# A change to a kernel

A Trainium2 kernel in raw Bass. Each change is traced through the code before it is run; then its result is given, and at the end why.

## The inputs

From the reference program:

~~~python
D_MODEL = 1024
BATCH = 1
SEQ = 256
DEPTH = 2
N_MIXERS = 2
EPS = 1e-6
BLOCK = 128
RET_HEADS = D_MODEL // 256
RET_DK = 256
RET_DV = 2 * RET_DK
RET_QK = RET_HEADS * RET_DK
RET_V = RET_HEADS * RET_DV
RET_IN = 2 * RET_QK + 2 * RET_V
ROPE_BASE = 10000.0
SB_HEADS = D_MODEL // 64
SB_DH = 64
SB_IN = 3 * SB_HEADS * SB_DH
D_FF = 2816
CONV_W = 3
DEPTH_2 = 1
D_MIX = D_MODEL
D_MLSTM = D_MIX // 2
D_MOBA = D_MIX - D_MLSTM
MLSTM_HEADS = 4
MLSTM_HEAD_DIM = D_MLSTM // MLSTM_HEADS
MLSTM_CHUNK = 64
CONV_WIDTH = 4
MOBA_HEADS = 8
MOBA_HEAD_DIM = D_MOBA // MOBA_HEADS
MOBA_BLOCK = 256
MOBA_TOPK = 3
MOBA_Q_CHUNK = 32
N_GROUPS = 4
EXPERTS_PER_GROUP = 8
N_EXPERTS = N_GROUPS * EXPERTS_PER_GROUP
EXPERT_TOPK = 2
D_EXPERT = 512
MOE_ROW_BLOCK = 256
IN_COLS = 4 * D_MLSTM + 2 * MLSTM_HEADS + 3 * D_MOBA
_drawn_inputs = setup_inputs
def setup_inputs(seed=0):
    out = dict(first_inputs(seed))
    for name, value in second_inputs(seed + 1).items():
        if name != "x":
            out[name + "_2"] = value
    return out
def setup_inputs(seed=0):
    import zlib
    import numpy as np
    out = dict(_drawn_inputs(seed))
    spreads = {}
    factors = {'sb_norm': 3.939,
     'b_ada_2': 3.206,
     'g_norm1_2': 8.0,
     'b_conv_2': 128.002,
     'g_mlstm_head_2': 8.0,
     'g_norm2_2': 4.693,
     'b_router_group_2': 64.0,
     'b_router_expert_2': 8.0,
     'g_final_2': 20.82}
    for name, (base, spread) in spreads.items():
        noise = np.random.default_rng([zlib.crc32(name.encode()), seed]).standard_normal(out[name].shape)
        drawn = base * np.exp(spread * noise) if base else spread * noise
        out[name] = __import__('jax').numpy.asarray(drawn.astype(out[name].dtype))
    for name, factor in factors.items():
        out[name] = (out[name] * factor).astype(out[name].dtype)
    return out
~~~

## The kernel

This version passes the check below. Parts that the changes do not touch are left out, as marked.

~~~python
from contextlib import ExitStack
import numpy as np
import concourse.bass as bass
from concourse import mybir
P = 128
D = 1024
T = 256
NT = T // P
KD = D // P
C = 512
EPS = 1e-6
RH, RDK, RDV = 4, 256, 512
RV = RH * RDV
SH, SDH = 16, 64
FF = 2816
FP = FF // P
LH, LDH = 4, 128
MH, MDH = 8, 64
# ... lines 19 to 24 left out
TRI = 3 * P
# ... lines 26 to 28 left out
I32 = mybir.dt.int32
U32 = mybir.dt.uint32
ALU = mybir.AluOpType
ACT = mybir.ActivationFunctionType
# ... lines 33 to 39 stand in the diff
NCONST = _at
NKEPT = CONST["iota"][1]
SMALL = {}
_at = 0
for _name, _n in (("ret_norm", KD), ("sb_norm", KD), ("ffn_norm", 2 * KD), ("g1", KD), ("g2", KD), ("c", KD),
# ... lines 45 to 48 left out
NSMALL = _at
def shape_constants():
    i = np.arange(P)
    s, t = i[:, None], i[None, :]
    out = np.zeros((P, NCONST), np.float32)
    def put(name, value):
        a, b = CONST[name]
# ... lines 56 to 62 stand in the diff
    decay = np.zeros((P, RH, TRI))
    for h in range(RH):
        log_g = np.log(1.0 - 2.0 ** (-5.0 - h))
        diag = np.where(s <= t, np.exp((t - s) * log_g), 0.0)
        decay[:, h] = np.concatenate([diag, np.exp((t - s + P) * log_g), diag], 1) * RDK ** -0.5
# ... lines 68 to 74 left out
def rows(w):
    return w.rearrange("(k p) n -> p k n", p=P)
def weight_plan(A):
    units = []
    def wide(phase, slot, w, c0):
        units.append((phase, slot, [((0, KD), (0, C), rows(w)[:, :, c0:c0 + C])]))
# ... lines 81 to 91 left out
    for u in range(4):
        wide("ret_qk", u % 2, A["ret_w_in"][0], u * C)
    for u in range(8):
        wide("ret_vg", u % 2, A["ret_w_in"][0], (4 + u) * C)
    for u, s in enumerate((2, 0, 1, 2)):
# ... lines 97 to 106 stand in the diff
    ffn_down(1, (2, 0, 1, 2, 0, 1))
    gates = 4 * LH * LDH
    for c0, s in zip((0, C, gates + 8, gates + 8 + C, 2 * C, 3 * C, gates + 8 + 2 * C), (2, 0, 1, 2, 0, 1, 2)):
        wide("mix_in", s, A["w_in_2"][0], c0)
# ... lines 111 to 113 left out
class Link:
    def __init__(self, eng, sem):
        self.eng, self.sem, self.n, self.off = eng, sem, 0, None
    def __call__(self, ins):
        ins.then_inc(self.sem, 1)
        self.n += 1
        self.eng.wait_ge(self.sem, self.n if self.off is None else self.off + self.n)
    def enter(self, i, per):
        self.start, self.per, self.off = self.n, per, i * per
    def leave(self, trips):
        assert self.n - self.start == self.per, (self.n - self.start, self.per)
        self.n, self.off = self.start + trips * self.per, None
def build(nc, A, out):
    units = weight_plan(A)
# ... lines 128 to 130 left out
    halves, count, n_halves = {}, {}, 0
    for phase, ns in phases.items():
        tail = units[ns[-1]][2][0][1]
        halves[phase], count[phase] = n_halves, 2 * len(ns) - (1 if tail == 2 else 0)
        n_halves += count[phase]
    PROJECTIONS = ("ret_out", "down0", "sb_out", "down1", "mix_out")
    holder, before = [None] * 6, []
# ... lines 138 to 140 left out
    with ExitStack() as ctx:
        def sb(name, shape, dt=F32):
            return ctx.enter_context(nc.sbuf_tensor(name, shape, dt))
        names = set()
        def sem(name):
            assert name not in names
            names.add(name)
            return ctx.enter_context(nc.semaphore(name))
        ring = [sb(f"ring{s}", [P, KD * C]) for s in range(3)]
        x = sb("x", [P, NT, D])
        xn = sb("xn", [P, NT, D])
        hT = sb("hT", [P, KD, T])
        const = sb("const", [P, NKEPT])
        small = sb("small", [P, NSMALL])
        stat = sb("stat", [P, 64])
        credit = sb("credit", [P, 8])
# ... lines 157 to 162 left out
        with ExitStack() as moved:
            moved.enter_context(nc.sbuf_tensor("pad0", [P, 1152], F32))
            selT = moved.enter_context(nc.sbuf_tensor("selection_turned", [P, T], F32R))
# ... lines 166 to 171 stand in the diff
            hTl = split.enter_context(nc.sbuf_tensor("h_low", [P, KD, T], F32R))
            w_hi = [split.enter_context(nc.sbuf_tensor(f"w_high{i}", [P, KD, T], F32R)) for i in range(2)]
            w_lo = [split.enter_context(nc.sbuf_tensor(f"w_low{i}", [P, KD, T], F32R)) for i in range(2)]
        ring += [sb(f"ring{s}", [P, KD * C]) for s in range(3, 6)]
        wide = [r[:, :].rearrange("p (k n) -> p k n", k=KD) for r in ring]
        tall = [r[:, :].rearrange("p (k n) -> p k n", k=4) for r in ring]
        def carve(start, *dims):
            n = int(np.prod(dims))
            assert start + n <= ARENA, (start, dims)
            v = arena[:, start:start + n]
            if len(dims) == 2:
                v = v.rearrange("p (a b) -> p a b", a=dims[0])
            if len(dims) == 3:
                v = v.rearrange("p (a b c) -> p a b c", a=dims[0], b=dims[1])
            return v
        ps = ctx.enter_context(nc.psum_tensor("ps", [P, 8, C], F32))
        def k_(name):
            a, b = CONST[name]
            return const[:, a:b] if b <= NKEPT else arena[:, ARENA - NCONST + a:ARENA - NCONST + b]
# ... lines 191 to 197 stand in the diff
        tables_in = sem("tables_in")
        x_in, ident_in, const_in, small_in, row_in = [sem("x_in0"), sem("x_in1")], sem("ident_in"), sem("const_in"), sem("small_in"), sem("row_in")
        out_done, first_in, out_ready = sem("out_done"), sem("first_in"), sem("out_ready")
        x_new = sem("x_new")
        dve_chain, act_chain, over_chain = sem("dve_chain"), sem("act_chain"), sem("over_chain")
        norm_ss, norm_ms, norm_sd, norm_xn = sem("norm_ss"), sem("norm_ms"), sem("norm_sd"), sem("norm_xn")
        norm_tr, norm_ha, norm_hv = sem("norm_tr"), sem("norm_ha"), sem("norm_hv")
        norm_hi, norm_lo = sem("norm_high"), sem("norm_low")
        hi_done, lo_done, wide_mm = sem("hi_done"), sem("lo_done"), sem("wide_mm")
        src_hi, src_lo, tile0_mm = sem("src_high"), sem("src_low"), sem("tile0_mm")
# ... lines 208 to 302 left out
        def tiles_normed(pe, r, k):
            pe.wait_ge(norm_lo, 4 * N_TR[r] + k // 2 + 1)
# ... lines 305 to 330 left out
        def split_high(act, phase, h, i=None, per=0):
            n, m = phases[phase][h // 2], halves[phase] + h
            slot, off = units[n][1], (0 if i is None else i * (per // 4 * 16 * len(units[n][2])))
            if phase == "ret_qk" and h == 0:
                act.wait_ge(first_in, 16)
            else:
                act.wait_ge(ring_in[slot], off + arrivals(n))
            if m >= 2:
                act.wait_ge(wide_mm, (m - 1) if i is None else i * per + (m - 1))
            for raw, (hi,) in pieces(phase, slot, h, (w_hi[m % 2],)):
                nc.scalar.activation(hi, raw, ACT.Copy).then_inc(hi_done, 1)
        def split_low(dve, phase, h, i=None, per=0, eng=nc.vector):
            n, m = phases[phase][h // 2], halves[phase] + h
            slot = units[n][1]
            for c, (raw, (hi, lo)) in enumerate(pieces(phase, slot, h, (w_hi[m % 2], w_lo[m % 2]))):
                dve.wait_ge(hi_done, (2 * m + c + 1) if i is None else i * (2 * per) + (2 * m + c + 1))
                last = eng.tensor_tensor(lo, raw, hi.bitcast(F32), ALU.subtract)
            last.then_inc(lo_done, 1)
        def src_count(phase, h):
            return sum(count[p] for p in PROJECTIONS[:PROJECTIONS.index(phase)]) + h
        def src_high(act, phase, src, h, ready):
            act.wait_ge(*ready(h))
            ks = slice(2 * (h % 4), 2 * (h % 4) + 2)
            nc.scalar.activation(hTh[:, ks, :], src[:, 2 * h:2 * h + 2, :], ACT.Copy).then_inc(src_hi, 1)
        def src_low(dve, phase, src, h):
            dve.wait_ge(src_hi, src_count(phase, h) + 1)
            ks = slice(2 * (h % 4), 2 * (h % 4) + 2)
            nc.vector.tensor_tensor(hTl[:, ks, :], src[:, 2 * h:2 * h + 2, :], hTh[:, ks, :].bitcast(F32),
                                    ALU.subtract).then_inc(src_lo, 1)
        def project_act(act, phase, src, ready, done=0, between=None):
            n = count[phase]
            wide_done(act, halves[phase])
            for h in range(done, min(4, n)):
                src_high(act, phase, src, h, ready)
            for h in range(n):
                if h + 2 < n:
                    wide_done(act, halves[phase] + h + 1)
                    split_high(act, phase, h + 2)
                if h + 4 < n:
                    src_high(act, phase, src, h + 4, ready)
                if between is not None:
                    between(h)
        def project_dve(dve, phase, src, between=None, done=0):
            n = count[phase]
            for h in range(done, min(4, n)):
                src_low(dve, phase, src, h)
            for h in range(n):
                if h + 2 < n:
                    split_low(dve, phase, h + 2)
                if h + 4 < n:
                    src_low(dve, phase, src, h + 4)
                if between is not None:
                    between(h)
        def wide_done(eng, n, i=None, per=0):
            eng.wait_ge(wide_mm, n if i is None else i * per + n)
        def split_ready(pe, phase, h, i=None, per=0):
# ... lines 387 to 394 stand in the diff
                        tiles_normed(nc.tensor, r, k)
                    hi, lo = w_hi[buf][:, k, f * P:(f + 1) * P], w_lo[buf][:, k, f * P:(f + 1) * P]
                    nc.tensor.matmul(o, hi, hTh[:, k, :], start=(k == 0), stop=False)
# ... lines 398 to 413 stand in the diff
            for h in range(n):
                if between is not None:
                    between(h)
                buf = split_ready(pe, phase, h)
                pe.wait_ge(src_lo, src_count(phase, h) + 1)
                w = [b[:, :, :].rearrange("p k n -> p (k n)") for b in (w_hi[buf], w_lo[buf])]
                for t in range(NT):
                    for kc in range(2):
                        first, end = (h == 0 and kc == 0), (h == n - 1 and kc == 1)
                        hi, lo = (s[:, 2 * (h % 4) + kc, t * P:(t + 1) * P] for s in (hTh, hTl))
                        for a, b, c in ((hi, 0, 0), (hi, 1, 1), (lo, 0, 2)):
                            for half in range(2):
                                cols = slice(kc * D + half * C, kc * D + (half + 1) * C)
                                last = nc.tensor.matmul(ps[:, 4 + 2 * t + half, :], a, w[b][:, cols],
                                                        start=(first and c == 0), stop=(end and c == 2))
                    if h == n - 1 and t == 0:
                        last.then_inc(tile0_mm, 1)
                last.then_inc(wide_mm, 1)
# ... lines 432 to 460 left out
        r_s, r_d, r_o, r_sq, r_ms, r_sd, r_y, r_t, r_ta, r_tv = (
            sem("r_" + n) for n in ("scores", "decayed", "o", "squares", "means", "roots", "y", "turned",
# ... lines 463 to 466 left out
        ada_acc = carve(8704, 12 * C)
# ... lines 468 to 470 left out
        up_id, up_cv, up_free, up_si, up_h = (
            sem("up_" + n) for n in ("identity", "convolved", "free", "silu", "h"))
        ada_in = [sem("ada_in0"), sem("ada_in1")]
        perm_in = sem("perm_in")
# ... lines 475 to 496 stand in the diff
        om = carve(5128, NT, C)
        va = carve(6152, NT, C)
        hm = carve(7176, NT, C)
        mixT = xn[:, :, :].rearrange("p a (b t) -> p (a b) t", t=T)
# ... lines 501 to 577 left out
        def _(sp):
# ... lines 579 to 614 left out
            def last_downs(r):
                N = TILES * (r + 1) - 2
# ... lines 617 to 621 left out
                for e in range(2):
                    dst, src, done = expert_tile(N + e)
                    sp.dma_start(dst[:, 2:4, :], src[:, 2:4, :]).then_inc(done, 16)
            for N in range(NS):
# ... lines 626 to 632 left out
                dst, src, done = expert_tile(N)
# ... lines 634 to 653 left out
        def _(pool):
# ... lines 655 to 666 left out
            def ada_load(nb, kh):
                pool.dma_start(ada_w[kh], w_ada[:, 4 * kh:4 * kh + 4, bass.ds(nb * C, C)]).then_inc(ada_in[kh], 16)
            pool.wait_ge(wide_mm, 2)
# ... lines 670 to 672 left out
            with pool.Fori(1, NB) as nb:
                for kh in range(2):
                    pool.wait_ge(ada_used, nb * 2 + (kh - 1))
                    ada_load(nb, kh)
            pool.wait_ge(ada_used, 2 * NB)
            pool.wait_ge(ada_ms, 2)
            for m in range(4):
                pool.dma_start(modr[:, m * KD:(m + 1) * KD],
                               msum[32 * m:32 * m + 1, :].rearrange("a (p k) -> a p k", p=P)).then_inc(mods_in, 16)
# ... lines 682 to 701 stand in the diff
            pool.dma_start(bg[0:LH, 0:1], A["b_gates_2"][0:1, 0:LH].rearrange("a h -> h a")).then_inc(mix_small, 16)
            pool.dma_start(bg[0:LH, 1:2], A["b_gates_2"][0:1, LH:2 * LH].rearrange("a h -> h a")).then_inc(mix_small, 16)
            pool.dma_start(ghead, A["g_mlstm_head_2"][0:1, :].broadcast_to([P, C])).then_inc(mix_small, 16)
            pool.dma_start(sel4[0:LH, :, :].rearrange("p a b -> p (a b)"), A["sel4"]).then_inc(mix_small, 16)
# ... lines 706 to 708 left out
            pool.wait_ge(lo_done, halves["mix_out"])
# ... lines 710 to 712 left out
            pool.dma_start(wr[:, :, 0:NG], A["w_router_group_2"][0].rearrange("(p k) n -> p k n", p=P)).then_inc(r_in, 16)
            pool.dma_start(wr[:, :, NG:], A["w_router_expert_2"][0].rearrange("(p k) n -> p k n", p=P)).then_inc(r_in, 16)
# ... lines 715 to 717 left out
        def _(pe):
            pe.wait_ge(ident_in, 16)
            norm_pe(pe, 0)
            with pe.Fori(0, 2) as i:
                for h in range(4):
                    buf = split_ready(pe, "ret_qk", h, i, 4)
                    pe.wait_ge(rqk_free, i * 4 + (h + 1))
                    by_feature(h, buf, None if h else 0).then_inc(wide_mm, 1)
            with pe.Fori(0, 4) as i:
                for b in range(2):
                    pe.wait_ge(rvg_fa, i * 2 + (b + 1))
                    pe.wait_ge(rvg_fv, i * 2 + (b + 1))
                    for c in range(2):
                        buf = split_ready(pe, "ret_vg", 2 * b + c, i, 4)
# ... lines 732 to 782 left out
            def ffn(l):
                with pe.Fori(0, 5) as i:
                    for h in range(4):
                        buf = split_ready(pe, f"up{l}", h, i, 4)
                        pe.wait_ge(up_free, i * 4 + ((FP + 4) * l + h + 1))
                        by_feature(h, buf, None if h else 2 * l + 1).then_inc(wide_mm, 1)
                        if l == 0:
                            pe.wait_ge(ada_in[h % 2], i * 32 + (16 * (h // 2) + 16))
                            if h % 2 == 0:
                                pe.wait_ge(ada_ev, i * 2 + (h // 2 + 1))
                            ada_part(4 + h // 2, h % 2)
                for h in (20, 21):
                    buf = split_ready(pe, f"up{l}", h)
                    pe.wait_ge(up_free, (FP + 4) * l + h + 1)
                    by_feature(h % 4, buf).then_inc(wide_mm, 1)
                    if l == 0:
                        pe.wait_ge(ada_in[h % 2], 16 * (NB - 1))
                        if h % 2 == 0:
                            pe.wait_ge(ada_ev, NB - 1)
                        ada_part(4, h % 2)
# ... lines 803 to 808 stand in the diff
                                last = nc.tensor.matmul(ps[32 * m:32 * (m + 1), 2 + half, :], ones[:, 0:32],
                                                        ada_acc[:, q * D + half * C:q * D + (half + 1) * C],
                                                        start=True, stop=True)
# ... lines 812 to 821 left out
            pe.wait_ge(const_in, 16)
            ffn(0)
            pe.wait_ge(ada_ev, 2 + NB)
            pe.wait_ge(x_new, update(1))
            for g, q in enumerate((2, 5)):
                for half in range(2):
                    last = nc.tensor.matmul(ps[:, 4 + 2 * g + half, :], ones,
                                            ada_acc[:, q * D + half * C:q * D + (half + 1) * C],
# ... lines 830 to 898 stand in the diff
            normed_whole(pe, 5)
            pe.wait_ge(mix_small, 80)
            for g in range(2):
# ... lines 902 to 906 left out
            for h in range(MIX):
                buf = split_ready(pe, "mix_in", h)
# ... lines 909 to 1115 left out
        def _(act):
# ... lines 1117 to 1156 left out
            for h in range(RH):
                ret_squares(h)
                if h >= 1:
                    ret_copy(h - 1)
                if h < 2:
                    split_high(act, "ret_out", h)
# ... lines 1163 to 1168 stand in the diff
                    act.wait_ge(wide_mm, off + (halves[f"up{l}"] + 2 * b + j + 1))
                    if split is not None:
                        split_high(act, f"up{l}", 2 * b + j + 2, split, 8)
                    elif b < 2:
                        split_high(act, f"up{l}", off + 2 * b + j + 2)
# ... lines 1174 to 1179 stand in the diff
                    for gv in range(2):
                        at = (l * 2 + gv) * FP
                        last = nc.scalar.activation(
                            cv[:, j, gv * T:(gv + 1) * T], ps[:, (2 * b + j) % 4, gv * T:(gv + 1) * T], ACT.Identity,
                            scale=small[:, bass.ds(n * 3 + (w0 + at * 3 + 2), 1)],
                            bias=small[:, bass.ds(n + (b0 + at), 1)])
# ... lines 1186 to 1195 stand in the diff
                    nc.scalar.activation(credit[:, 7:8], small[:, 0:1], ACT.Silu)
                    for b in range(4):
                        for j in range(2):
# ... lines 1199 to 1202 left out
                def ada_rest(h):
                    if h == 1:
# ... lines 1205 to 1208 left out
                        nc.scalar.activation(msum[64:128, :].rearrange("p (h n) -> p h n", h=2), ps[64:128, 2:4, :],
                                             ACT.Copy).then_inc(ada_ms, 1)
                    if h == 6:
                        act.wait_ge(ada_used, 2 * NB)
                        nc.scalar.activation(ada_acc[:, (NB - 1) * C:NB * C], ps[:, 0, :], ACT.Copy).then_inc(ada_ev, 1)
                project_act(act, f"down{l}", hff, hff_ready(l), 2, None if l else ada_rest)
            split_high(act, "up0", 0)
            norm_act(act, 1)
# ... lines 1217 to 1264 stand in the diff
            split_high(act, "up1", 1)
            ffn(1)
            split_high(act, "mix_in", 0)
# ... lines 1268 to 1274 left out
            nc.scalar.activation(rows4[0:LH, 2, :], rows4[0:LH, 2, :], ACT.Ln, bias=1.0).then_inc(l_ln, 1)
            w0, b0 = SMALL["conv2_w"][0], SMALL["conv2_b"][0]
            for q in range(4):
# ... lines 1278 to 1281 left out
                for f in range(2):
                    n = 2 * q + f
                    last = nc.scalar.activation(cvm[:, f, :], ps[:, q, f * T:(f + 1) * T], ACT.Identity,
                                                scale=small[:, w0 + 4 * n + 3:w0 + 4 * n + 4],
                                                bias=small[:, b0 + n:b0 + n + 1])
# ... lines 1287 to 1315 left out
            for h in range(MH):
                act.wait_ge(b_mx, h + 1)
                for blk, (c0, c1) in enumerate(((0, P), (P, TRI))):
                    last = nc.scalar.activation(m_sc[h % 3][:, c0:c1], m_sc[h % 3][:, c0:c1], ACT.Exp,
                                                bias=mst[:, 4 * h + blk:4 * h + blk + 1],
# ... lines 1321 to 1393 left out
        def _(dve):
# ... lines 1395 to 1468 left out
            def ffn(l):
                base = (FP + 4) * l
                def pair(b, j, off, split):
# ... lines 1472 to 1500 left out
                    dve.wait_ge(up_free, off + (base + 4 + 2 * b + j + 1))
                    dve.wait_ge(up_si, off + (FP * l + 2 * b + j + 1))
# ... lines 1503 to 1507 left out
                            pair(b, j, i * 8, i)
                link.leave(2)
                for b in range(3):
# ... lines 1511 to 1517 stand in the diff
                mr = modr[:, :].rearrange("p (m k) -> p m k", m=4)
                dve.wait_ge(mods_in, 64)
                ba = b_ada.rearrange("p (m k) -> p m k", m=6)
                dve.wait_ge(perm_in, 16 * (2 + KD))
                for m, row in enumerate((ba[:, 0, :], ba[:, 1, :], perm[:, 0, :], perm[:, 1, :])):
                    last = nc.vector.tensor_tensor(mr[:, m, :], mr[:, m, :], row, ALU.add)
                link(last)
                for n, (sh, scl, g) in enumerate(((0, 1, s_("g1")), (2, 3, perm[:, 2, :]))):
                    nc.vector.tensor_copy(mods[:, 2 * n + 1, :], mr[:, sh, :])
# ... lines 1527 to 1584 stand in the diff
            norm_dve(dve, link, 3)
            nc.vector.memset(credit[:, 0:1], 0.0).then_inc(up_free, 4)
            split_norm(dve, 3, 1)
            split_low(dve, "up1", 1)
# ... lines 1589 to 1600 left out
            row = lambda n: rows4[0:LH, n, :]
# ... lines 1602 to 1928 left out
    A = {n[3:-5]: nc.dram_tensor(n, a.shape, mybir.dt.from_np(a.dtype), kind="ExternalInput").ap()
         for n, a in arrays.items()}
# ... lines 1931 to 1934 left out
~~~

## The check

Each version is built for the chip and then run in the instruction-level simulator with its race detector on. The run must end, and the outputs must be finite and agree with the reference within bounds. A version can fail by a data race, a semaphore race, a deadlock, NaN or inf, wrong values, a read of memory that it has not written, or a refusal by the build. The simulator fills memory that was never written with NaN and refuses most reads of bytes that still belong to an earlier tile.

## Change 1, to the kernel above

~~~diff
--- before.py
+++ after.py
@@ -33,7 +33,7 @@
 AX = mybir.AxisListType.X
 CONST = {}
 _at = 0
-for _name, _n in (("ident", P), ("ones", P), ("after", P), ("before", P), ("upto", P), ("future", TRI),
+for _name, _n in (("ident", P), ("ones", P), ("minus_from", P), ("before", P), ("upto", P), ("future", TRI),
                   ("iota", T), ("decay", RH * TRI), ("cos", 2 * T), ("sin", 2 * T)):
     CONST[_name] = (_at, _at + _n)
     _at += _n
@@ -56,7 +56,7 @@
         out[:, a:b] = value.reshape(P, b - a)
     put("ident", np.eye(P))
     put("ones", np.ones((P, P)))
-    put("after", (s > t))
+    put("minus_from", -1.0 * (s >= t))
     put("before", (s < t))
     put("upto", (s <= t))
     put("future", np.concatenate([np.where(t > s, NEG, 0.0), np.zeros((P, P)), np.where(t > s, NEG, 0.0)], 1))
@@ -97,10 +97,12 @@
         down("ret_out", s, A["ret_w_out"][0], 4 * u, 4)
     ffn_up(0, (0, 1))
     ffn_down(0, (2, 1, 0, 2, 1, 0))
-    for u in range(4):
-        wide("sb_qk", (2, 1)[u % 2], A["sb_w_in"][0], u * C)
     for u in range(2):
         wide("sb_v", (2, 1)[u], A["sb_w_in"][0], (4 + u) * C)
+    w = rows(A["sb_w_in"][0])
+    for u in range(4):
+        units.append(("sb_qk", (2, 1)[u % 2], [((0, KD), (0, T), w[:, :, u * T:(u + 1) * T]),
+                                               ((0, KD), (T, C), w[:, :, D + u * T:D + (u + 1) * T])]))
     for u, s in enumerate((0, 2)):
         down("sb_out", s, A["sb_w_out"][0], 4 * u, 4)
     ffn_up(1, (1, 0))
@@ -166,6 +168,9 @@
             moved.enter_context(nc.sbuf_tensor("pad1", [P, 1024], F32))
             y_hi = moved.enter_context(nc.sbuf_tensor("y_high", [P, D], F32R))
             y_lo = moved.enter_context(nc.sbuf_tensor("y_low", [P, D], F32R))
+            moved.enter_context(nc.sbuf_tensor("pad2", [P, 16000 - 4480], F32))
+            ident_r = moved.enter_context(nc.sbuf_tensor("ident_rounded", [P, P], F32R))
+            hide = moved.enter_context(nc.sbuf_tensor("hide", [P, 2, P], F32R))
         arena = sb("arena", [P, ARENA])
         with ExitStack() as split:
             hTh = split.enter_context(nc.sbuf_tensor("h_high", [P, KD, T], F32R))
@@ -191,7 +196,7 @@
         def s_(name):
             a, b = SMALL[name]
             return small[:, a:b]
-        ident, ones, after, before_m, upto = (k_(n) for n in ("ident", "ones", "after", "before", "upto"))
+        ident, ones, minus_from, before_m, upto = (k_(n) for n in ("ident", "ones", "minus_from", "before", "upto"))
         iota = k_("iota")
         ring_in = [sem(f"ring_in{s}") for s in range(9)]
         half_in = [sem(f"half_in{e}") for e in range(2)]
@@ -387,8 +392,8 @@
             m = halves[phase] + h
             pe.wait_ge(lo_done, (m + 1) if i is None else i * per + (m + 1))
             return m % 2
-        def by_feature(bank, buf, r=None):
-            for f in range(2):
+        def by_feature(bank, buf, r=None, fs=(0, 1)):
+            for f in fs:
                 o = ps[:, bank, f * T:(f + 1) * T]
                 for k in range(KD):
                     if r is not None and f == 0 and k % 2 == 0:
@@ -398,16 +403,18 @@
                     nc.tensor.matmul(o, hi, hTl[:, k, :], start=False, stop=False)
                     last = nc.tensor.matmul(o, lo, hTh[:, k, :], start=False, stop=(k == KD - 1))
             return last
-        def by_token(bank, buf, c):
+        def by_token(bank, buf, c, r=None):
             wh, wl = by_rows(w_hi[buf]), by_rows(w_lo[buf])
             for t in range(NT):
                 o = ps[:, bank + t, :]
-                for r in range(KD // 2):
-                    k = c * (KD // 2) + r
+                for row in range(KD // 2):
+                    k = c * (KD // 2) + row
+                    if r is not None and t == 0 and k % 2 == 0:
+                        tiles_normed(nc.tensor, r, k)
                     hi, lo = hTh[:, k, t * P:(t + 1) * P], hTl[:, k, t * P:(t + 1) * P]
-                    nc.tensor.matmul(o, hi, wh[:, r, :], start=(k == 0), stop=False)
-                    nc.tensor.matmul(o, hi, wl[:, r, :], start=False, stop=False)
-                    last = nc.tensor.matmul(o, lo, wh[:, r, :], start=False, stop=(k == KD - 1))
+                    nc.tensor.matmul(o, hi, wh[:, row, :], start=(k == 0), stop=False)
+                    nc.tensor.matmul(o, hi, wl[:, row, :], start=False, stop=False)
+                    last = nc.tensor.matmul(o, lo, wh[:, row, :], start=False, stop=(k == KD - 1))
             return last
         def project(pe, phase, between=None):
             n = count[phase]
@@ -475,22 +482,23 @@
         ada_used, ada_ev, ada_zero, ada_mods, ada_ms, mods_in, ada_gsum, ada_gate, ada_c, bias_in = (
             sem("ada_" + n) for n in ("used", "evicted", "zero", "mods", "mods_row", "mods_in", "gate_sum", "gate", "c",
                                       "bias_in"))
-        def sb_extra(buf):
-            flat = buf[:, :, :].rearrange("p a b -> p (a b)")
-            return [flat[:, 2 * TRI * i:2 * TRI * (i + 1)].rearrange("p (a b) -> p a b", a=2) for i in range(2)]
         sqk = carve(0, 8, C)
         sqk_t = sqk.rearrange("p a (b t) -> p (a b) t", b=2)
         sv = carve(4096, NT, D)
-        z_b = [carve(6144 + 768 * i, 2, TRI) for i in range(2)] + sb_extra(xn)
-        l_b = [carve(7680 + 768 * i, 2, TRI) for i in range(2)] + sb_extra(hT)
-        sp_b = [carve(9216 + 768 * i, 2, TRI) for i in range(2)]
-        a_b = [carve(10752 + 768 * i, 2, TRI) for i in range(2)]
+        l_b = [carve(6144 + 768 * i, 2, TRI) for i in range(2)]
+        sp_b = [carve(7680 + 768 * i, 2, TRI) for i in range(2)]
+        a_b = [carve(9216 + 768 * i, 2, TRI) for i in range(2)]
         soT = carve(12288, KD, T)
-        sqk_fa, sqk_fv, sv_a, sv_v = (
-            sem("s_" + n) for n in ("qk_fa", "qk_fv", "v_a", "v_v"))
-        s_z, s_zc, s_l, s_sp, s_m1, s_ex, s_la, s_a, s_m2, s_o, s_ot = (
-            sem("s_" + n) for n in ("z", "zcopy", "log", "softplus", "masked", "excl", "log_a", "a", "a_masked",
-                                    "o", "oT"))
+        minus_ones = carve(16000 + 3 * P, P)
+        GROUPS = SH // 2
+        sqk_fa, sqk_fv, sv_a, sv_v, s_hide = (
+            sem("s_" + n) for n in ("qk_fa", "qk_fv", "v_a", "v_v", "hide"))
+        s_z, s_l, s_sp, s_in, s_a, s_o, s_ot = (
+            sem("s_" + n) for n in ("z", "log", "softplus", "summed", "a", "o", "oT"))
+        def z_bank(g):
+            return 0 if g == GROUPS - 1 else 2 + 2 * (g % 2)
+        def o_bank(g):
+            return 2 if g >= GROUPS - 2 else 6 + g // 2 % 2
         qkm = carve(0, 2 * LH, T)
         qka = carve(2048, 2 * MH // 2, T)
         vm = carve(4096, NT, LH * (LDH + 1))
@@ -682,20 +690,6 @@
             for g, m in enumerate((2, 5)):
                 pool.dma_start(gates[:, g, :], A["b_ada_2"][0:1, m * D:(m + 1) * D].broadcast_to([P, D]))\
                     .then_inc(bias_in, 16)
-            def mask(buf, g, ready, done):
-                pool.wait_ge(ready, g + 1)
-                diag = buf[:, :, :].rearrange("p h (b t) -> p h b t", b=3)[:, :, 0:3:2, :]
-                m = before_m.unsqueeze(1).unsqueeze(1).broadcast_to([P, 2, 2, P])
-                nc.gpsimd.tensor_tensor(diag, diag, m, ALU.mult).then_inc(done, 1)
-            pool.wait_ge(const_in, 16)
-            for g in range(0, SH // 2, 2):
-                for d in range(2):
-                    mask(sp_b[d], g + d, s_sp, s_m1)
-                if g >= 2:
-                    for d in range(2):
-                        mask(a_b[d], g - 2 + d, s_a, s_m2)
-            for d in range(2):
-                mask(a_b[d], SH // 2 - 2 + d, s_a, s_m2)
             pool.wait_ge(x_new, update(2))
             pool.dma_start(w8, A["w_in_2"][0].rearrange("(k p) n -> p k n", p=P)[:, :, 4 * LH * LDH:4 * LH * LDH + 8])\
                 .then_inc(mix_small, 16)
@@ -803,6 +797,7 @@
                 def last_ada(h):
                     if h == 0:
                         pe.wait_ge(ada_ev, 2 + NB - 1)
+                    if h == 1:
                         pe.wait_ge(up_free, 4 + 20)
                         for half in range(2):
                             for m, q in enumerate((0, 1, 3, 4)):
@@ -830,69 +825,87 @@
                                             start=True, stop=True)
             last.then_inc(ada_gsum, 1)
             norm_pe(pe, 2)
-            with pe.Fori(0, 2) as i:
-                for h in range(4):
-                    buf = split_ready(pe, "sb_qk", h, i, 4)
-                    pe.wait_ge(sqk_fv if h % 2 else sqk_fa, i * 2 + (h // 2 + 1))
-                    by_feature(h, buf, None if h else 2).then_inc(wide_mm, 1)
-            pe.wait_ge(ada_gate, 4)
             for h in range(4):
                 buf = split_ready(pe, "sb_v", h)
-                by_token(4 + 2 * (h // 2), buf, h % 2).then_inc(wide_mm, 1)
+                by_token(2 * (h // 2), buf, h % 2, 2 if h < 2 else None).then_inc(wide_mm, 1)
             def sb_z(g):
+                pe.wait_ge(sqk_fa, g // 2 + 1)
+                pe.wait_ge(sqk_fv, g // 2 + 1)
                 if g == 0:
-                    pe.wait_ge(sqk_fa, 2 + 4)
-                    pe.wait_ge(sqk_fv, 2 + 4)
+                    pe.wait_ge(sv_a, 2)
+                    pe.wait_ge(sv_v, 2)
+                    pe.wait_ge(s_hide, 1)
+                    pe.wait_ge(ada_gate, 4)
                 if g >= 2:
-                    pe.wait_ge(s_zc, g - 1)
+                    pe.wait_ge(s_a, g - 1)
                 for hh in range(2):
                     rows = slice(hh * SDH, (hh + 1) * SDH)
                     q, k = sqk_t[rows, g, :], sqk_t[rows, KD + g, :]
-                    bank = 2 * (g % 2) + hh
-                    nc.tensor.matmul(ps[:, bank, 0:T], k[:, 0:P], q, start=True, stop=True)
-                    last = nc.tensor.matmul(ps[:, bank, T:TRI], k[:, P:T], q[:, P:T], start=True, stop=True)
+                    z = ps[:, z_bank(g) + hh, :]
+                    nc.tensor.matmul(z[:, 0:T], k[:, 0:P], q, start=True, stop=True)
+                    nc.tensor.matmul(z[:, T:TRI], k[:, P:T], q[:, P:T], start=False, stop=True, skip_group_check=True)
+                for hh in range(2):
+                    diag = ps[:, z_bank(g) + hh, 0:TRI].rearrange("p (b t) -> p b t", b=3)[:, 0:3:2, :]
+                    last = nc.tensor.matmul(diag, ident_r[:, :], hide[:, :, :], start=False, stop=True, skip_group_check=True)
                 last.then_inc(s_z, 1)
-            def sb_excl(g):
-                pe.wait_ge(s_m1, g + 1)
-                if g == 0:
-                    pe.wait_ge(sv_a, 2)
-                    pe.wait_ge(sv_v, 2)
-                else:
-                    pe.wait_ge(s_la, g)
+            def sb_sum(g):
+                pe.wait_ge(s_sp, g + 1)
                 for hh in range(2):
-                    sp = sp_b[g % 2][:, hh, :]
-                    nc.tensor.matmul(ps[:, 4 + hh, 0:T], after, sp[:, 0:T], start=True, stop=False)
-                    nc.tensor.matmul(ps[:, 4 + hh, P:T], ones, sp[:, T:TRI], start=False, stop=True)
-                    last = nc.tensor.matmul(ps[:, 4 + hh, T:TRI], after, sp[:, T:TRI], start=True, stop=True)
-                last.then_inc(s_ex, 1)
+                    z, sp = ps[:, z_bank(g) + hh, :], sp_b[g % 2][:, hh, :]
+                    nc.tensor.matmul(z[:, 0:T], minus_from, sp[:, 0:T], start=False, stop=True, skip_group_check=True)
+                    nc.tensor.matmul(z[:, P:T], minus_ones, sp[:, T:TRI], start=False, stop=True, skip_group_check=True)
+                    last = nc.tensor.matmul(z[:, T:TRI], minus_from, sp[:, T:TRI], start=False, stop=True,
+                                            skip_group_check=True)
+                last.then_inc(s_in, 1)
             def sb_o(g):
-                pe.wait_ge(s_m2, g + 1)
-                if g >= 2:
-                    pe.wait_ge(s_ot, g - 1)
+                pe.wait_ge(s_a, g + 1)
+                if g == 4:
+                    pe.wait_ge(s_ot, 2)
                 for hh in range(2):
                     h = 2 * g + hh
                     a = a_b[g % 2][:, hh, :]
-                    o = ps[hh * SDH:(hh + 1) * SDH, 6 + g % 2, :]
-                    nc.tensor.matmul(o[:, 0:T], sv[:, 0, h * SDH:(h + 1) * SDH], a[:, 0:T], start=True, stop=False)
+                    o = ps[hh * SDH:(hh + 1) * SDH, o_bank(g), g % 2 * T:(g % 2 + 1) * T]
+                    nc.tensor.matmul(o[:, 0:T], sv[:, 0, h * SDH:(h + 1) * SDH], a[:, 0:T], start=True, stop=False,
+                                     skip_group_check=True)
                     last = nc.tensor.matmul(o[:, P:T], sv[:, 1, h * SDH:(h + 1) * SDH], a[:, T:TRI],
-                                            start=False, stop=True)
+                                            start=False, stop=True, skip_group_check=True)
                 last.then_inc(s_o, 1)
-            GROUPS = SH // 2
-            for g in range(4):
+            for u in range(4):
+                buf = split_ready(pe, "sb_qk", 2 * u)
+                if u:
+                    pe.wait_ge(sqk_fa, u)
+                else:
+                    pe.wait_ge(sv_a, 1)
+                    pe.wait_ge(sv_v, 1)
+                by_feature(0, buf, None, (0,))
+                if u >= 1:
+                    sb_z(2 * u - 2)
+                    sb_z(2 * u - 1)
+                by_feature(0, buf, None, (1,)).then_inc(wide_mm, 1)
+                if u >= 2:
+                    sb_o(2 * u - 4)
+                    sb_o(2 * u - 3)
+                buf = split_ready(pe, "sb_qk", 2 * u + 1)
+                if u:
+                    pe.wait_ge(sqk_fv, u)
+                by_feature(1, buf, None, (0,))
+                if u >= 1:
+                    sb_sum(2 * u - 2)
+                by_feature(1, buf, None, (1,)).then_inc(wide_mm, 1)
+                if u >= 1:
+                    sb_sum(2 * u - 1)
+            for g in (6, 7):
                 sb_z(g)
-            for g in range(0, GROUPS, 2):
-                sb_excl(g)
-                if g >= 2:
-                    sb_o(g - 2)
-                    sb_o(g - 1)
-                sb_excl(g + 1)
-                for z in (g + 4, g + 5):
-                    if z < GROUPS:
-                        sb_z(z)
-            sb_o(GROUPS - 2)
-            sb_o(GROUPS - 1)
-            pe.wait_ge(s_ot, SH // 2)
-            project(pe, "sb_out")
+            for g in (4, 5):
+                sb_o(g)
+            pe.wait_ge(s_ot, 6)
+            def last_groups(h):
+                for g in (6, 7):
+                    if h == 1:
+                        sb_sum(g)
+                    if h == 2:
+                        sb_o(g)
+            project(pe, "sb_out", last_groups)
             norm_pe(pe, 3)
             ffn(1)
             norm_pe(pe, 5)
@@ -1163,6 +1176,10 @@
             ret_copy(RH - 1)
             project_act(act, "ret_out", yT, yT_ready)
             def ffn(l):
+                def ada_evict(off, b):
+                    act.wait_ge(ada_used, off + (2 * b + 2))
+                    nc.scalar.activation(ada_acc[:, bass.ds(off * (C // 2) + b * C, C)], ps[:, 4 + b % 2, :], ACT.Copy)\
+                        .then_inc(ada_ev, 1)
                 def pair(b, j, off, split):
                     n = off + (2 * b + j)
                     w0, b0 = SMALL["conv_w"][0], SMALL["conv_b"][0]
@@ -1174,6 +1191,8 @@
                     else:
                         if j == 1:
                             src_high(act, f"down{l}", hff, 0, hff_ready(l))
+                        if j == 1 and l == 0:
+                            ada_evict(off, b)
                         split_high(act, f"down{l}", j)
                         if j == 1:
                             src_high(act, f"down{l}", hff, 1, hff_ready(l))
@@ -1186,10 +1205,8 @@
                     last.then_inc(up_id, 1)
                     act.wait_ge(up_cv, off + (FP * l + 2 * b + j + 1))
                     nc.scalar.activation(cv[:, j, 0:T], cv[:, j, 0:T], ACT.Silu).then_inc(up_si, 1)
-                    if l == 0 and j == 1:
-                        act.wait_ge(ada_used, off + (2 * b + 2))
-                        nc.scalar.activation(ada_acc[:, bass.ds(off * (C // 2) + b * C, C)], ps[:, 4 + b % 2, :], ACT.Copy)\
-                            .then_inc(ada_ev, 1)
+                    if l == 0 and j == 1 and (split is not None or b < 2):
+                        ada_evict(off, b)
                 if l == 0:
                     nc.scalar.activation(credit[:, 5:6], small[:, 0:1], ACT.Copy).then_inc(ada_ev, 2)
                 with act.Fori(0, 2) as i:
@@ -1217,48 +1234,52 @@
             split_norm(act, 1, 0)
             split_high(act, "up0", 1)
             ffn(0)
-            split_high(act, "sb_qk", 0)
+            split_high(act, "sb_v", 0)
             norm_act(act, 2)
-            nc.scalar.activation(credit[:, 4:5], small[:, 0:1], ACT.Copy).then_inc(sqk_fa, 2)
             split_norm(act, 2, 0)
-            split_high(act, "sb_qk", 1)
-            for h in range(8):
-                wide_done(act, halves["sb_qk"] + h + 1)
-                if h % 2 == 0:
-                    nc.scalar.activation(sqk[:, h, :], ps[:, h % 4, :], ACT.Copy).then_inc(sqk_fa, 1)
-                split_high(act, *(("sb_qk", h + 2) if h < 6 else ("sb_v", h - 6)))
+            split_high(act, "sb_v", 1)
             for h in range(4):
                 wide_done(act, halves["sb_v"] + h + 1)
                 if h % 2:
                     u = h // 2
-                    nc.scalar.activation(sv[:, 0, u * C:(u + 1) * C], ps[:, 4 + 2 * u, :], ACT.Copy).then_inc(sv_a, 1)
-                if h < 2:
-                    split_high(act, "sb_v", h + 2)
+                    nc.scalar.activation(sv[:, 0, u * C:(u + 1) * C], ps[:, 2 * u, :], ACT.Copy).then_inc(sv_a, 1)
+                split_high(act, *(("sb_v", h + 2) if h < 2 else ("sb_qk", h - 2)))
             def sb_log(gs):
                 for g in gs:
-                    z = ps[:, 2 * (g % 2):2 * (g % 2) + 2, 0:TRI]
                     act.wait_ge(s_z, g + 1)
-                    if g >= 4:
-                        act.wait_ge(s_la, g - 3)
-                    link(nc.scalar.activation(l_b[g % 4], z, ACT.Abs, scale=SDH ** -0.5))
-                    nc.scalar.activation(z_b[g % 4], z, ACT.Copy, scale=SDH ** -0.5).then_inc(s_zc, 1)
-                    link(nc.scalar.activation(l_b[g % 4], l_b[g % 4], ACT.Exp, scale=-1.0))
+                    if g >= 2:
+                        act.wait_ge(s_sp, g - 1)
+                    link(nc.scalar.activation(l_b[g % 2], ps[:, z_bank(g):z_bank(g) + 2, 0:TRI], ACT.Abs))
+                    link(nc.scalar.activation(l_b[g % 2], l_b[g % 2], ACT.Exp, scale=-1.0))
                 for g in gs:
-                    nc.scalar.activation(l_b[g % 4], l_b[g % 4], ACT.Ln, bias=1.0).then_inc(s_l, 1)
-            def sb_exp(g):
-                act.wait_ge(s_la, g + 1)
-                nc.scalar.activation(a_b[g % 2], a_b[g % 2], ACT.Exp).then_inc(s_a, 1)
-            act.wait_ge(mods_in, 64)
-            sb_log((0, 1))
-            sb_log((2, 3))
-            for g in range(0, SH // 2, 2):
-                sb_exp(g)
-                sb_exp(g + 1)
-                if g + 4 < SH // 2:
-                    sb_log((g + 4, g + 5))
-                if g >= 4:
-                    split_high(act, "sb_out", g // 2 - 2)
-            project_act(act, "sb_out", soT, soT_ready)
+                    nc.scalar.activation(l_b[g % 2], l_b[g % 2], ACT.Ln, bias=1.0).then_inc(s_l, 1)
+            def sb_exp(gs):
+                for g in gs:
+                    act.wait_ge(s_in, g + 1)
+                    if g >= 2:
+                        act.wait_ge(s_o, g - 1)
+                    nc.scalar.activation(a_b[g % 2], ps[:, z_bank(g):z_bank(g) + 2, 0:TRI], ACT.Exp).then_inc(s_a, 1)
+            for u in range(4):
+                if u >= 2:
+                    sb_exp((2 * u - 4, 2 * u - 3))
+                if u >= 1:
+                    sb_log((2 * u - 2, 2 * u - 1))
+                wide_done(act, halves["sb_qk"] + 2 * u + 1)
+                split_high(act, *(("sb_qk", 2 * u + 2) if u < 3 else ("sb_out", 0)))
+                nc.scalar.activation(sqk[:, u, :], ps[:, 0, :], ACT.Copy, scale=SDH ** -0.5).then_inc(sqk_fa, 1)
+                wide_done(act, halves["sb_qk"] + 2 * u + 2)
+                split_high(act, *(("sb_qk", 2 * u + 3) if u < 3 else ("sb_out", 1)))
+            src_high(act, "sb_out", soT, 0, soT_ready)
+            sb_exp((4, 5))
+            src_high(act, "sb_out", soT, 1, soT_ready)
+            sb_log((6, 7))
+            src_high(act, "sb_out", soT, 2, soT_ready)
+            wide_done(act, halves["sb_out"] + 1)
+            split_high(act, "sb_out", 2)
+            sb_exp((6, 7))
+            wide_done(act, halves["sb_out"] + 2)
+            split_high(act, "sb_out", 3)
+            src_high(act, "sb_out", soT, 3, soT_ready)
             split_high(act, "up1", 0)
             norm_act(act, 3)
             split_norm(act, 3, 0)
@@ -1511,7 +1532,7 @@
                     for j in range(2):
                         pair(b, j, 16, None)
                 project_dve(dve, f"down{l}", hff, None, 2)
-                split_low(dve, ("sb_qk", "mix_in")[l], 0)
+                split_low(dve, ("sb_v", "mix_in")[l], 0)
                 residual(dve, f"down{l}")
             ffn(0)
             def modulations():
@@ -1527,58 +1548,52 @@
                     link(nc.vector.scalar_tensor_tensor(out=mods[:, 2 * n, :], in0=mr[:, scl, :], scalar=1.0,
                                                         in1=g, op0=ALU.add, op1=ALU.mult))
             norm_dve(dve, link, 2)
-            nc.vector.memset(credit[:, 0:1], 0.0).then_inc(sqk_fv, 2)
             split_norm(dve, 2, 1)
-            split_low(dve, "sb_qk", 1)
+            split_low(dve, "sb_v", 1)
             dve.wait_ge(ada_gsum, 1)
             dve.wait_ge(bias_in, 32)
             for half in range(4):
                 gt = gates[:, half // 2, (half % 2) * C:(half % 2 + 1) * C]
                 nc.vector.tensor_tensor(gt, ps[:, 4 + half, :], gt, ALU.add).then_inc(ada_gate, 1)
-            for h in range(8):
-                if h % 2:
-                    wide_done(dve, halves["sb_qk"] + h + 1)
-                    nc.vector.tensor_copy(sqk[:, h, :], ps[:, h % 4, :]).then_inc(sqk_fv, 1)
-                split_low(dve, *(("sb_qk", h + 2) if h < 6 else ("sb_v", h - 6)))
+            nc.vector.tensor_copy(ident_r[:, :], ident)
+            nc.vector.memset(minus_ones, -1.0)
+            for b in range(2):
+                last = nc.vector.tensor_scalar(hide[:, b, :], before_m, -1.0, 2.0 ** 99, ALU.add, ALU.mult)
+            last.then_inc(s_hide, 1)
             for h in range(4):
                 if h % 2:
                     wide_done(dve, halves["sb_v"] + h + 1)
                     u = h // 2
-                    nc.vector.tensor_copy(sv[:, 1, u * C:(u + 1) * C], ps[:, 5 + 2 * u, :]).then_inc(sv_v, 1)
-                if h < 2:
-                    split_low(dve, "sb_v", h + 2)
-            def sb_softplus(g):
-                dve.wait_ge(s_zc, g + 1)
-                dve.wait_ge(s_l, g + 1)
-                if g >= 2:
-                    dve.wait_ge(s_ex, g - 1)
-                nc.vector.scalar_tensor_tensor(out=sp_b[g % 2], in0=z_b[g % 4], scalar=0.0, in1=l_b[g % 4],
-                                               op0=ALU.max, op1=ALU.add).then_inc(s_sp, 1)
-            def sb_log_a(g):
-                link(nc.vector.scalar_tensor_tensor(out=z_b[g % 4], in0=z_b[g % 4], scalar=0.0, in1=l_b[g % 4],
-                                                    op0=ALU.min, op1=ALU.subtract))
-                dve.wait_ge(s_ex, g + 1)
-                if g >= 2:
-                    dve.wait_ge(s_o, g - 1)
-                nc.vector.tensor_tensor(a_b[g % 2], z_b[g % 4], ps[:, 4:6, 0:TRI], ALU.subtract).then_inc(s_la, 1)
+                    nc.vector.tensor_copy(sv[:, 1, u * C:(u + 1) * C], ps[:, 2 * u + 1, :]).then_inc(sv_v, 1)
+                split_low(dve, *(("sb_v", h + 2) if h < 2 else ("sb_qk", h - 2)))
+            def sb_softplus(gs):
+                for g in gs:
+                    dve.wait_ge(s_l, g + 1)
+                    if g >= 2:
+                        dve.wait_ge(s_in, g - 1)
+                    nc.vector.scalar_tensor_tensor(out=sp_b[g % 2], in0=ps[:, z_bank(g):z_bank(g) + 2, 0:TRI], scalar=0.0,
+                                                   in1=l_b[g % 2], op0=ALU.max, op1=ALU.add).then_inc(s_sp, 1)
             def sb_copy(g):
-                dve.wait_ge(s_o, g + 1)
-                nc.vector.tensor_copy(soT[:, g, :], ps[:, 6 + g % 2, 0:T]).then_inc(s_ot, 1)
-            for g in range(0, SH // 2, 2):
-                sb_softplus(g)
-                sb_softplus(g + 1)
-                dve.wait_ge(s_sp, g + 2)
-                sb_log_a(g)
-                sb_log_a(g + 1)
-                if g >= 2:
-                    sb_copy(g - 2)
-                    sb_copy(g - 1)
-            split_low(dve, "sb_out", 0)
-            sb_copy(SH // 2 - 2)
-            sb_copy(SH // 2 - 1)
+                dve.wait_ge(s_o, g + 2)
+                nc.vector.tensor_copy(soT[:, g:g + 2, :].rearrange("p a b -> p (a b)"), ps[:, o_bank(g), :]).then_inc(s_ot, 2)
+            for u in range(4):
+                if u >= 2:
+                    sb_copy(2 * u - 4)
+                if u >= 1:
+                    sb_softplus((2 * u - 2, 2 * u - 1))
+                split_low(dve, *(("sb_qk", 2 * u + 2) if u < 3 else ("sb_out", 0)))
+                wide_done(dve, halves["sb_qk"] + 2 * u + 2)
+                nc.vector.tensor_copy(sqk[:, 4 + u, :], ps[:, 1, :]).then_inc(sqk_fv, 1)
+                split_low(dve, *(("sb_qk", 2 * u + 3) if u < 3 else ("sb_out", 1)))
             src_low(dve, "sb_out", soT, 0)
-            split_low(dve, "sb_out", 1)
-            project_dve(dve, "sb_out", soT, None, 1)
+            sb_copy(4)
+            src_low(dve, "sb_out", soT, 1)
+            sb_softplus((6, 7))
+            src_low(dve, "sb_out", soT, 2)
+            split_low(dve, "sb_out", 2)
+            split_low(dve, "sb_out", 3)
+            sb_copy(6)
+            src_low(dve, "sb_out", soT, 3)
             modulations()
             split_low(dve, "up1", 0)
             residual(dve, "sb_out")
~~~

### Trace

1. Diff in order.
 - `after` becomes `minus_from`, same width; `sb_v` units precede `sb_qk`; each `sb_qk` unit carries q columns in 0:T and k columns in T:C.
 - `pad2`, `ident_r` and `hide` are laid under the arena; `by_feature` gets `fs`, `by_token` gets `r`.
 - `z_b` and the xn/hT extras go; `l_b` is at 6144, `sp_b` at 7680, `a_b` at 9216, `minus_ones` at 16384.
 - Pool's masks go; `last_ada` matmuls move to h == 1.
 - PE: sb_v in banks 0-3, q/k in 0-1, z in 2-5 (g 7 in 0-1), o in 6, 7, then 2.
 - ACT: `ada_evict` moves earlier; `sb_log`/`sb_exp` are rewritten; `act.wait_ge(mods_in, 64)` goes.
 - DVE: new masks, softplus from PSUM, paired copies.

2. Addresses. 1152 + 256 + 1024 + 1024 + 1024 = 4480, so `pad2` ends at word 16000. `ident_r` is 16000-16128, `hide` 16128-16384, `minus_ones` 16384-16512, with no mutual overlap. `ada_acc` ends at 8704 + 6144 = 14848, below them. Lines 463-466 and 468-470 and the size of ARENA are left out.

3. Unit layout. Unit u gives half 2u = q columns u*256.. and half 2u+1 = the k columns. `by_feature(0, ...)` fills bank 0 with groups 2u and 2u+1, copied to `sqk[:, u, :]`, which is `sqk_t` index 2u+f. K goes to `sqk[:, 4 + u, :]`, index 8+g. `sb_z` reads g and KD+g: they agree. `split_low` expects two pieces a half; `pieces` takes phase, slot and h, not the unit list.

4. Do the lost `sqk_fa`/`sqk_fv` credits expose bank 0 to norm reads? The gate sums sit in 4-7 across `norm_pe(pe, 2)`, so the transposes appear to use 0-3. `by_token` at k = 0 and 2 calls `tiles_normed`. The low split is issued after `norm_dve` and its high part after `norm_act`; the Trainium skill gives ACT and DVE strict FIFO queues. For h = 1, k = 4 and 6 wait on; h = 2 follows. The exact norm waits are left out, but nothing printed contradicts this.

5. Mask arithmetic. `hide` = (before - 1)·2^99: 0 where s < t, else -2^99. It is added on columns 0:128 and 256:384. Abs, Exp(-x) and Ln(1+0) give 0; max(z,0) gives 0, so masked softplus is 0. `minus_from` subtracts the sum over s >= j, giving z - sp_j - later terms, which is log a. `minus_ones` adds the second key tile to columns 128:256. Exp of -2^99 is 0. The q scale of 1/8 replaces the old one. The values hold and stay finite.

6. Written bits. `z[:, 0:T]` has start=True and clears the bank; `z[:, T:TRI]` finds clear bits and overwrites; mask and sums then find set bits and add. ACT and DVE reads do not alter the bits, as the Trainium skill states under PSUM. For o, group 2n+1 clears bits of group 2n's finished columns only; data stays.

7. Bank reuse. z(2) in 2-3 waits `s_a >= 1`; z(6) waits 5, so exp(4) has read. z(7) in 0-1 waits `sqk_fa`, `sqk_fv >= 4`. o(4) in bank 6 waits `s_ot >= 2`. o(6) in bank 2 waits `s_a >= 7`. `project` writes 4-7 after `s_ot >= 6`, when copies 0, 2 and 4 have read 6 and 7 and exp(5) has read 4-5. Bank 4's first z waits `ada_gate >= 4`. No collision.

8. Deadlock, run by hand. At u = 1, z(0), z(1) give `s_z` 2, log gives `s_l` 2, softplus `s_sp` 2, sums `s_in` 2. At u = 2, exp(0,1) gives `s_a` 2, z(2) needs 1, o(0,1) give `s_o` 2, copy gives `s_ot` 2. At u = 3, exp(2,3) needs `s_o >= 2`. In the tail, exp(4,5) needs `s_in` 6, z(6,7) run, o(4,5) give `s_o` 6, copy(4) gives `s_ot` 6. Project h = 0 then runs; sums 6 and 7 at h = 1 need `s_sp` 8, and softplus comes before DVE's `split_low(sb_out, 2)`. ACT's exp(6) needs `s_in` 7; o(6,7) at h = 2; copy(6) feeds h = 3. The cycle never closes.

9. Buffer reuse and `ada_evict`. `l_b` waits `s_sp >= g-1`, `sp_b` waits `s_in >= g-1`, `a_b` waits `s_o >= g-1`. `hTh`/`hTl` are overwritten by src splits only after `wide_done` for all eight q/k halves. The early `ada_evict` waits `ada_used >= 22`, which PE reaches without that ACT copy; `ada_ev` reaches 2 + 11 for h = 0. These close.

10. The removed waits. Pool's `const_in` went with its masks; PE still waits for it, and DVE follows PE's results. The other is `act.wait_ge(mods_in, 64)`, which stood just before `sb_log((0, 1))`. Its producers are four Pool DMAs, `modr[...]` from `msum[32 * m:32 * m + 1, :]`. What was it for? ACT reads neither modr nor mods there, so it guarded a later overwrite of `msum`, 1024 words wide. The first writes after it were `z_b` at 6144-7680 and `l_b` at 7680-9216; norm 2 had already rewritten xn. Since `ada_acc` holds 8704 up, the likely home is within 6144-8704.

11. Do the new writes meet that range? `l_b` covers 6144-7680 and `sp_b` 7680-9216: all of it. Is another order left? ACT's first Abs waits `s_z >= 1`, from PE waits on `sqk_*`, `sv_*`, `s_hide` and `ada_gate`. `ada_gate` follows DVE's `bias_in >= 32`, from DMAs issued after the mods DMAs on Pool's queue. The Trainium skill says two DMAs on one queue are not ordered in completion. The remaining `mods_in` wait is DVE's, in `modulations`, after the attention block. So no wait on `mods_in` itself stands between the `msum` read and the ACT or DVE overwrite. The `msum` declaration itself is left out, which leaves doubt.

12. Weighing. Arithmetic, banks, counts and progress all hold. The one exposed place is the dropped `mods_in` wait, with `l_b` and `sp_b` written over the span it guarded. A race there would be met before any wrong value, since the detector needs only the missing order. The forecast is a data race between the mods DMA and the softplus scratch, with a pass possible if `msum` lies elsewhere.

Verdict before the run: it fails with a data race (chance of passing: 46 in 100).

### Result

The version passed the check. It also gave the right result on a Trainium2 chip.

## Why change 1 passed

A near version failed with a data race:

~~~text
PsumBankConflict: PSUM bank conflict (core 0): DVE READ(ps) and the earlier PE WRITE(ps) both use PSUM bank 6, partitions 0-31, and nothing orders them: the earlier instruction is PE instruction #2874 and engine DVE is only synchronized with PE instructions through #2872.
Prior Instruction I-2592 :  PE Matmult out=[dt.float32@ps_set+3456:[[4096, 64], [1, 128]]] in=[dt.float32@arena_set+10240:[[17472, 128], [1, 128]], dt.float32@arena_set+5248:[[17472, 128], [1, 64]]] start_tensor_calc=False stop_tensor_calc=True tile_size=(128, 64) tile_position=(0, 0) 
[cut]
~~~

From that version to this one (the hunks that bear on the fault; 7 others are left out):

~~~diff
--- before.py
+++ after.py
@@ -498,7 +498,6 @@
         def z_bank(g):
             return 0 if g == GROUPS - 1 else 2 + 2 * (g % 2)
-        def o_region(g):
-            bank, at = (z_bank(g), 0) if g >= GROUPS - 2 else (6 + g // 2 % 2, g % 2 * T)
-            return ps[:, bank, at:at + T]
+        def o_bank(g):
+            return 2 if g >= GROUPS - 2 else 6 + g // 2 % 2
         qkm = carve(0, 2 * LH, T)
         qka = carve(2048, 2 * MH // 2, T)
@@ -860,10 +860,10 @@
             def sb_o(g):
                 pe.wait_ge(s_a, g + 1)
-                if 4 <= g < GROUPS - 2:
-                    pe.wait_ge(s_ot, g - 3)
+                if g == 4:
+                    pe.wait_ge(s_ot, 2)
                 for hh in range(2):
                     h = 2 * g + hh
                     a = a_b[g % 2][:, hh, :]
-                    o = o_region(g)[hh * SDH:(hh + 1) * SDH, :]
+                    o = ps[hh * SDH:(hh + 1) * SDH, o_bank(g), g % 2 * T:(g % 2 + 1) * T]
                     nc.tensor.matmul(o[:, 0:T], sv[:, 0, h * SDH:(h + 1) * SDH], a[:, 0:T], start=True, stop=False,
                                      skip_group_check=True)
@@ -1570,11 +1574,10 @@
                     nc.vector.scalar_tensor_tensor(out=sp_b[g % 2], in0=ps[:, z_bank(g):z_bank(g) + 2, 0:TRI], scalar=0.0,
                                                    in1=l_b[g % 2], op0=ALU.max, op1=ALU.add).then_inc(s_sp, 1)
-            def sb_copy(gs):
-                for g in gs:
-                    dve.wait_ge(s_o, g + 1)
-                    nc.vector.tensor_copy(soT[:, g, :], o_region(g)).then_inc(s_ot, 1)
+            def sb_copy(g):
+                dve.wait_ge(s_o, g + 2)
+                nc.vector.tensor_copy(soT[:, g:g + 2, :].rearrange("p a b -> p (a b)"), ps[:, o_bank(g), :]).then_inc(s_ot, 2)
             for u in range(4):
                 if u >= 2:
-                    sb_copy((2 * u - 4, 2 * u - 3))
+                    sb_copy(2 * u - 4)
                 if u >= 1:
                     sb_softplus((2 * u - 2, 2 * u - 1))
~~~

The easiest place to break is the output bank, now shared by two groups: `o_bank` puts groups 0 and 1 in bank 6 at columns 0 and 256. `dve.wait_ge(s_o, g + 2)` keeps it right, since `sb_copy(0)` reads only after both groups' matmuls.

The near version copied each group alone after `s_o, g + 1`. Its message names a PE write at `ps_set+3456`: 6·512 + 384, bank 6, the odd group's `o[:, P:T]`. Operand 10240 is 9984 + 256, the second key tile of `a_b[1]`; 5248 is 4096 + 1024 + 128, head 2. So it is group 1's write, while the DVE read knew PE only through #2872; likely the read is the copy of group 0. The columns differ, but the bank and partitions 0-31 are the same. The rule, from the message and the Trainium skill's page on PSUM: two engines need an order per bank and quadrant, not per address.

The return path holds too: `if g == 4: pe.wait_ge(s_ot, 2)` lets group 4 into bank 6 only after the joint copy.

The kernel before the change used `6 + g % 2`: neighbouring groups had different banks, and `s_ot, g - 1` guarded reuse.

The trace in hindsight. Step 10 went wrong, and steps 11 and 12 built on it. It put `msum` "within 6144-8704" because the deleted `act.wait_ge(mods_in, 64)` stood before `sb_log((0, 1))`; the declaration is not printed, so this was a guess about purpose. That nothing but `mods_in` could order the two was assumed, and a race there also needs an overlap, and none was shown. Printed offsets left other homes: `ada_acc` ends at 14848, and the new scratch of `l_b`, `sp_b` and `a_b` ends at 10752. The passing run reported no such race.

Step 7 concluded "No collision" after checking only reuse across pairs. It did not ask whether DVE could read group 0 while PE wrote group 1 in the same bank. `s_o, g + 2` beside `o_bank(g)` answers it: the copy waits for 2, 4, 6 and 8.

Step 6 is loose: `start=True` clears the bits of the whole bank in those quadrants, harmless here as the even group is finished.

To carry over. When two groups are packed into one PSUM bank, check that a reader on another engine waits for the last write to the whole bank and quadrant, not only for its own columns, or that the write still to come waits for the reader. In SBUF, a wait deleted between a DMA's read and an engine's write, as here, can be called a data race only once an overlap of bytes and the lack of any other order are shown.
